# A change to a kernel

A Trainium2 kernel in Tile for eight cores. Each change is traced through the code before it is run; then its result is given, and at the end why.

## The inputs

From the reference program:

~~~python
D_MODEL = 2048
BATCH = 1
SEQ = 512
DEPTH = 1
HEAD_DIM = 128
D_MIX = D_MODEL
GLA_HEADS = D_MIX // 2 // HEAD_DIM
GLA_DK = HEAD_DIM // 2
GLA_DV = HEAD_DIM
GLA_RANK = 16
GLA_TAU = 16.0
GLA_CHUNK = 64
FOX_HEADS = D_MIX // 4 // HEAD_DIM
FOX_BLOCK = 128
MEM_HEADS = 4
MEM_TOKENS = 256
N_OUT_HEADS = GLA_HEADS + FOX_HEADS + MEM_HEADS
D_FF = 4 * D_MODEL
EPS = 1e-6
kernel_name = "hymba_gla_fox_memory_layer"
_drawn_inputs = setup_float32
def setup_float32(seed: int = 0) -> dict:
    key = jax.random.key(0)
    ks = jax.random.split(key, 20)
    n = jax.random.normal
    d_in = sum(_in_widths())
    return {
        "x": n(ks[0], (BATCH, SEQ, D_MODEL), jnp.float32),
        "mem": n(ks[1], (BATCH, MEM_TOKENS, D_MODEL), jnp.float32),
        "attn_norm_g": 1.0 + 0.02 * n(ks[2], (D_MODEL,), jnp.float32),
        "w_in": n(ks[3], (D_MODEL, d_in), jnp.float32) * D_MODEL ** -0.5,
        "gla_a_w2": n(ks[4], (GLA_RANK, GLA_HEADS * GLA_DK), jnp.float32) * GLA_RANK ** -0.5,
        "gla_a_b": 0.5 * n(ks[5], (GLA_HEADS * GLA_DK,), jnp.float32),
        "fox_f_b": 3.0 + 0.5 * n(ks[6], (FOX_HEADS,), jnp.float32),
        "fox_q_norm_g": 1.0 + 0.02 * n(ks[7], (HEAD_DIM,), jnp.float32),
        "fox_k_norm_g": 1.0 + 0.02 * n(ks[8], (HEAD_DIM,), jnp.float32),
        "mem_norm_g": 1.0 + 0.02 * n(ks[9], (D_MODEL,), jnp.float32),
        "w_mem_kv": n(ks[10], (D_MODEL, 2 * MEM_HEADS * HEAD_DIM), jnp.float32) * D_MODEL ** -0.5,
        "mem_q_norm_g": 1.0 + 0.02 * n(ks[11], (HEAD_DIM,), jnp.float32),
        "mem_k_norm_g": 1.0 + 0.02 * n(ks[12], (HEAD_DIM,), jnp.float32),
        "out_norm_g": 1.0 + 0.02 * n(ks[13], (N_OUT_HEADS * HEAD_DIM,), jnp.float32),
        "w_out": n(ks[14], (N_OUT_HEADS * HEAD_DIM, D_MODEL), jnp.float32) * (N_OUT_HEADS * HEAD_DIM) ** -0.5,
        "mlp_norm_g": 1.0 + 0.02 * n(ks[15], (D_MODEL,), jnp.float32),
        "w_up": n(ks[16], (D_MODEL, D_FF), jnp.float32) * D_MODEL ** -0.5,
        "w_down": n(ks[17], (D_FF, D_MODEL), jnp.float32) * D_FF ** -0.5,
    }
def setup_float32(seed=0):
    import zlib
    import numpy as np
    out = dict(_drawn_inputs(seed))
    spreads = {}
    factors = {'attn_norm_g': 2.889,
     'fox_q_norm_g': 8.0,
     'fox_k_norm_g': 8.0,
     'mem_norm_g': 7.567,
     'mem_q_norm_g': 8.0,
     'mem_k_norm_g': 8.0,
     'out_norm_g': 5.206,
     'mlp_norm_g': 9.009}
    for name, (base, spread) in spreads.items():
        noise = np.random.default_rng([zlib.crc32(name.encode()), seed]).standard_normal(out[name].shape)
        drawn = base * np.exp(spread * noise) if base else spread * noise
        out[name] = __import__('jax').numpy.asarray(drawn.astype(out[name].dtype))
    for name, factor in factors.items():
        out[name] = (out[name] * factor).astype(out[name].dtype)
    return out
def setup_inputs():
    return {k: jnp.asarray(v).astype(jnp.bfloat16) for k, v in setup_float32(0).items()}
~~~

## The kernel

This version passes the check below.

~~~python
import numpy as np
import concourse.bass as bass
from concourse import mybir
BF = mybir.dt.bfloat16
F32 = mybir.dt.float32
U8 = mybir.dt.uint8
AF = mybir.ActivationFunctionType
ALU = mybir.AluOpType
AX = mybir.AxisListType
GROUP = [list(range(8))]
EPS = 1e-6
NEG = -1.0e30
def input_shard_spec():
    eight = ("core_a", "core_b", "hbm")
    return {"w_up": (None, eight), "w_down": (None, eight)}
def _tables():
    flags = np.zeros((8, 2), np.float32)
    thr = np.zeros((8, 512), np.float32)
    for c in range(8):
        fox = c < 4
        flags[c] = [float(fox), float(not fox)]
        thr[c] = np.arange(512) if fox else 255.0
    return flags, thr
def kernel(tc, ins, outs):
    import ml_dtypes
    nc = tc.nc
    bf16 = ml_dtypes.bfloat16
    out = outs[0]
    x = ins["x"][0]
    mem = ins["mem"][0]
    w_in = ins["w_in"].rearrange("(k p) c -> p k c", p=128)
    w_mkv = ins["w_mem_kv"].rearrange("(k p) c -> p k c", p=128)
    w_out = ins["w_out"].rearrange("(k p) c -> p k c", p=128)
    w_up = ins["w_up"].rearrange("(k p) c -> p k c", p=128)
    w_dn = ins["w_down"].rearrange("(r f p) c -> p f r c", p=128, r=8)
    flags_np, thr_np = _tables()
    per_core = np.zeros((8, 128, 6), np.float32)
    per_core[:, :, 0:2] = flags_np[:, None, :]
    per_core[:, :, 2:6] = thr_np.reshape(8, 4, 128).transpose(0, 2, 1)
    per_core_d = nc.inline_tensor(per_core, name="hy_core")
    ident_d = nc.inline_tensor(np.eye(128, dtype=np.float32).astype(bf16), name="hy_ident")
    tri_np = (np.arange(128)[:, None] <= np.arange(128)[None, :]).astype(np.float32)
    band_np = tri_np.astype(bf16)
    band_d = nc.inline_tensor(band_np, name="hy_band")
    jj, ii = np.meshgrid(np.arange(128), np.arange(128), indexing="ij")
    keep_np = ((jj // 32 == ii // 32) & (jj <= ii)).astype(np.uint8)
    keep_d = nc.inline_tensor(keep_np, name="hy_keep")
    pid = nc.sync.partition_id()
    pid_pool = nc.gpsimd.partition_id()
    is_mem = pid // 4
    import contextlib
    with contextlib.ExitStack() as st:
        cst = st.enter_context(tc.sbuf_pool(name="cst", bufs=1))
        big = st.enter_context(tc.sbuf_pool(name="big", bufs=1))
        wk = st.enter_context(tc.sbuf_pool(name="wk", bufs=1))
        ps = st.enter_context(tc.psum_pool(name="ps", bufs=6))
        pst = st.enter_context(tc.psum_pool(name="pst", bufs=2))
        def psum(shape, dt=F32, name="mm"):
            return ps.tile(shape, dt, name=name, tag="mm")
        def psum_t(shape, dt=BF, name="tr"):
            return pst.tile(shape, dt, name=name, tag="tr")
        nc.scalar.preload_act_table_set("natural_log_exp_and_others")
        st.enter_context(tc.manual_schedule(engines={mybir.EngineType.PE, mybir.EngineType.SP}))
        wz = wk.tile([128, 512], BF, name="wz", tag="sq")
        nc.vector.memset(wz[:], 0.0)
        pw = psum([128, 512], name="pw")
        def warm(n, pw):
            for _ in range(n):
                nc.tensor.matmul(pw[:], lhsT=wz[:, 0:128], rhs=wz[:], start=True, stop=True)
        warm(4, pw)
        pid_pe = nc.tensor.partition_id()
        koff = (pid_pe // 4) * 512
        warm(4, pw)
        def col(dst, start, n):
            nc.sync.dma_start(out=dst, in_=w_in[:, :, bass.ds(start, n)])
        def unit(name, shape, dt=BF, tag=None):
            return big.tile(shape, dt, name=name, tag=tag or name)
        grow = cst.tile([32, 128], BF, name="grow")
        ident = cst.tile([128, 128], BF, name="ident")
        w2 = cst.tile([16, 128], BF, name="w2")
        ab = cst.tile([128, 1], BF, name="ab")
        for hh in range(2):
            nc.gpsimd.dma_start(out=w2[:, hh * 64:hh * 64 + 64], in_=ins["gla_a_w2"][:, bass.ds(pid_pool * 64, 64)])
            nc.gpsimd.dma_start(out=ab[hh * 64:hh * 64 + 64, :], in_=ins["gla_a_b"][bass.ds(pid_pool * 64, 64)].unsqueeze(1))
        pcore = cst.tile([128, 6], F32, name="pcore")
        nc.gpsimd.dma_start(out=pcore[:], in_=per_core_d[bass.ds(pid_pool, 1), :, :].rearrange("o p c -> (o p) c"))
        fb4 = cst.tile([128, 1], BF, name="fb4")
        nc.gpsimd.dma_start(out=fb4[:], in_=ins["fox_f_b"][bass.ds(pid_pool % 4, 1)].unsqueeze(1).to_broadcast([128, 1]))
        band = cst.tile([128, 128], BF, name="band")
        keep = cst.tile([128, 128], U8, name="keep")
        xr01, xr23, mr01 = [unit(n, [128, 2, 2048]) for n in ("xr01", "xr23", "mr01")]
        xr = [xr01[:, 0], xr01[:, 1], xr23[:, 0], xr23[:, 1]]
        mr = [mr01[:, 0], mr01[:, 1]]
        wp = [unit(f"wp{i}", [128, 2, 16, 128]) for i in range(3)]
        wqk, wq_, wk_, wv_, wgg, wgf = [wp[i // 2][:, i % 2] for i in range(6)]
        wv3 = unit("wv3", [128, 16, 146])
        nc.sync.dma_start(out=xr[0], in_=x[0:128, :])
        nc.sync.dma_start(out=ident[:], in_=ident_d[:, :])
        nc.sync.dma_start(out=grow[0:16, :], in_=ins["attn_norm_g"].rearrange("(k p) -> k p", p=128))
        nc.sync.dma_start(out=grow[16:32, :], in_=ins["mem_norm_g"].rearrange("(k p) -> k p", p=128))
        for b in range(1, 3):
            nc.sync.dma_start(out=xr[b], in_=x[b * 128:(b + 1) * 128, :])
        for kk in range(2):
            nc.sync.dma_start(out=xr[3][:, kk * 1024:(kk + 1) * 1024], in_=x[384:512, kk * 1024:(kk + 1) * 1024])
        for k in (0, 4, 8, 12):
            for i in range(2):
                nc.sync.dma_start(out=wqk[:, k:k + 4, i * 64:i * 64 + 64], in_=w_in[:, k:k + 4, bass.ds(pid * 64 + i * 512, 64)])
        for k in (0, 8):
            nc.sync.dma_start(out=wq_[:, k:k + 8, :], in_=w_in[:, k:k + 8, bass.ds(3088 + pid * 128 + is_mem * 1540, 128)])
        col(wv3[:, :, 128:144], 3072, 16)
        col(wv3[:, :, 144:145], 5136 + (pid % 4), 1)
        for k in (0, 8):
            nc.sync.dma_start(out=wv3[:, k:k + 8, 0:128], in_=w_in[:, k:k + 8, bass.ds(1024 + pid * 128, 128)])
        flags, thr = pcore[:, 0:2], pcore[:, 2:6]
        for b in range(2):
            nc.sync.dma_start(out=mr[b], in_=mem[b * 128:(b + 1) * 128, :])
        hg4 = cst.tile([128, 4], BF, name="hg4")
        for i, n in enumerate(["fox_q_norm_g", "mem_q_norm_g", "fox_k_norm_g", "mem_k_norm_g"]):
            nc.sync.dma_start(out=hg4[:, i:i + 1], in_=ins[n][:].unsqueeze(1))
        with tc.If(pid < 4) as cmp:
            for k in (0, 8):
                nc.sync.dma_start(out=wk_[:, k:k + 8, :], in_=w_in[:, k:k + 8, bass.ds(3600 + pid * 128, 128)])
            col(wv_, 4112 + pid * 128, 128)
        with cmp.Else():
            for k in (0, 8):
                nc.sync.dma_start(out=wk_[:, k:k + 8, :], in_=w_mkv[:, k:k + 8, bass.ds((pid % 4) * 128, 128)])
            nc.sync.dma_start(out=wv_, in_=w_mkv[:, :, bass.ds(512 + (pid % 4) * 128, 128)])
        nc.sync.dma_start(out=band[:], in_=band_d[:, :])
        nc.sync.dma_start(out=keep[:], in_=keep_d[:, :])
        gout = cst.tile([128, 256], BF, name="gout")
        og_g = ins["out_norm_g"]
        nc.sync.dma_start(out=gout[:, 0:128], in_=og_g[bass.ds(pid * 128, 128)].unsqueeze(0).to_broadcast([128, 128]))
        nc.sync.dma_start(out=gout[:, 128:256], in_=og_g[bass.ds(1024 + pid * 128, 128)].unsqueeze(0).to_broadcast([128, 128]))
        col(wgg, 2048 + pid * 128, 128)
        col(wgf, 4624 + pid * 128 + is_mem * 516, 128)
        wo = unit("wo", [128, 16, 256])
        for kb in range(0, 16, 8):
            nc.sync.dma_start(out=wo[:, kb:kb + 8, :], in_=w_out[:, kb:kb + 8, bass.ds(pid * 256, 256)])
        xow = cst.tile([128, 4, 256], BF, name="xow")
        nc.sync.dma_start(out=xow[:], in_=x.rearrange("(b p) d -> p b d", p=128)[:, :, bass.ds(pid * 256, 256)])
        gmc = cst.tile([128, 2], BF, name="gmc")
        for i in range(2):
            nc.sync.dma_start(out=gmc[:, i:i + 1], in_=ins["mlp_norm_g"][bass.ds(pid * 256 + i * 128, 128)].unsqueeze(1))
        wu = unit("wu", [128, 16, 1024])
        for k in [2 * r + i for i in range(2) for r in range(8)][:13]:
            nc.sync.dma_start(out=wu[:, k, :], in_=w_up[:, k, :])
        identf = cst.tile([128, 128], F32, name="identf")
        eps = cst.tile([128, 1], F32, name="eps")
        nc.vector.memset(eps[:], EPS)
        onesb = cst.tile([128, 128], BF, name="onesb")
        nc.vector.memset(onesb[:], 1.0)
        xT = big.tile([128, 16, 1024], BF, name="xT")
        A = cst.tile([128, 4, 128], BF, name="A")
        iot = cst.tile([128, 512], F32, name="iot")
        nc.gpsimd.iota(iot[:], pattern=[[1, 512]], base=0, channel_multiplier=0,
                       allow_small_or_imprecise_dtypes=True)
        rst = cst.tile([128, 8, 64], F32, name="rst")
        nc.gpsimd.memset(rst[:], 1.0)
        nc.gpsimd.memset(rst[:, :, 0:1], 0.0)
        u45 = unit("u45", [128, 2048], F32, "wd3")
        Crow = u45[:, 1536:2048]
        bias = [u45[:, 0:256], u45[:, 256:512], u45[:, 512:896], u45[:, 896:1408]]
        NB = [256, 256, 384, 512]
        for b in range(4):
            nc.gpsimd.tensor_scalar(out=bias[b], in0=iot[:, 0:NB[b]], scalar1=thr[:, b:b + 1], scalar2=NEG, op0=ALU.is_gt, op1=ALU.mult)
        gT = cst.tile([128, 32], F32, name="gT")
        pg = psum_t([128, 32], BF, "pg")
        nc.tensor.transpose(pg[:], grow[:], ident[0:32, 0:32])
        nc.vector.tensor_copy(gT[:], pg[:])
        nc.vector.tensor_copy(identf[:], ident[:])
        ss = cst.tile([128, 8], F32, name="ss")
        junk = wk.tile([128, 2048], BF, name="junk", tag="PT")
        def transposed(src, kk, bank):
            pt = bank([128, 8, 128], BF)
            for k8 in range(8):
                k = kk * 8 + k8
                nc.tensor.transpose(pt[:, k8, :], src[:, k * 128:(k + 1) * 128], ident[:])
            return pt
        def gained(pt, c0, g0, kk, eng, lo=0, hi=8):
            if eng == "v":
                nc.vector.tensor_tensor(
                    out=xT[:, kk * 8 + lo:kk * 8 + hi, c0:c0 + 128], in0=pt[:, lo:hi],
                    in1=gT[:, g0 + kk * 8 + lo:g0 + kk * 8 + hi].unsqueeze(2).to_broadcast([128, hi - lo, 128]), op=ALU.mult)
            else:
                for k8 in range(lo, hi):
                    k = kk * 8 + k8
                    nc.scalar.activation(out=xT[:, k, c0:c0 + 128], in_=pt[:, k8, :], func=AF.Copy,
                                         scale=gT[:, g0 + k:g0 + k + 1])
        def transpose_half(src, c0, g0, kk, eng, bank=psum_t):
            gained(transposed(src, kk, bank), c0, g0, kk, eng)
        def rsqrt_mean(dst, src, d):
            nc.scalar.activation(out=dst, in_=src, func=AF.Ln, scale=1.0 / d, bias=eps[0:src.shape[0], :])
            nc.scalar.activation(out=dst, in_=dst, func=AF.Exp, scale=-0.5)
        def proj(p, w, moving, k0=0, k1=16):
            for k in range(k0, k1):
                nc.tensor.matmul(p[:], lhsT=w[:, k, :], rhs=moving(k), start=(k == 0), stop=(k == 15))
        xmov = lambda k: xT[:, k, 0:512]
        smov = lambda k: xT[:, k, bass.ds(koff, 512)]
        def m_block(b, kk, eng):
            transpose_half(mr[b], 512 + b * 128, 16, kk, eng, psum)
        def square(src, col, eng):
            if eng == "s":
                nc.scalar.activation(out=junk[:], in_=src, func=AF.Square, accum_out=ss[:, col:col + 1])
            else:
                nc.vector.scalar_tensor_tensor(out=junkv[:], in0=src, scalar=1.0, in1=src, op0=ALU.mult, op1=ALU.mult,
                                               accum_out=ss[:, col:col + 1])
        gab = cst.tile([128, 4, 16], BF, name="gab")
        ffc_t = cst.tile([128, 4], F32, name="ffc")
        ffc = ffc_t[:]
        vg = cst.tile([128, 4, 128], BF, name="vg")
        rx = cst.tile([128, 4], F32, name="rx")
        def gv_mm(p, b, k0, k1):
            for k in range(k0, k1):
                nc.tensor.matmul(p[:], lhsT=xT[:, k, b * 128:(b + 1) * 128], rhs=wv3[:, k, 0:145],
                                 start=(k == 0), stop=(k == 15))
        def gv_block(b, p=None):
            if p is None:
                p = psum([128, 145])
                gv_mm(p, b, 0, 8)
            gv_mm(p, b, 8, 16)
            nc.vector.tensor_scalar(out=gab[:, b, :], in0=p[:, 128:144], scalar1=rx[:, b:b + 1], scalar2=None, op0=ALU.mult)
            nc.vector.tensor_scalar(out=ffc_t[:, b:b + 1], in0=p[:, 144:145], scalar1=rx[:, b:b + 1], scalar2=None, op0=ALU.mult)
            nc.scalar.activation(out=vg[:, b, :], in_=p[:, 0:128], func=AF.Copy, scale=rx[:, b:b + 1])
        gq = cst.tile([128, 2], F32, name="gq")
        g2 = cst.tile([128, 2], F32, name="g2")
        for i in range(2):
            nc.gpsimd.tensor_scalar(out=gq[:, i:i + 1], in0=hg4[:, 2 * i:2 * i + 1], scalar1=flags[:, 0:1], scalar2=None, op0=ALU.mult)
            nc.gpsimd.tensor_scalar(out=g2[:, i:i + 1], in0=hg4[:, 2 * i + 1:2 * i + 2], scalar1=flags[:, 1:2], scalar2=None, op0=ALU.mult)
        nc.gpsimd.tensor_tensor(out=gq[:], in0=gq[:], in1=g2[:], op=ALU.add)
        nc.gpsimd.tensor_scalar(out=gq[:, 0:1], in0=gq[:, 0:1], scalar1=128.0 ** -0.5, scalar2=None, op0=ALU.mult)
        abf = cst.tile([128, 1], F32, name="abf")
        nc.gpsimd.tensor_copy(abf[:], ab[:])
        fbf = cst.tile([128, 1], F32, name="fbf")
        nc.gpsimd.tensor_copy(fbf[:], fb4[:])
        qsc = cst.tile([128, 1], F32, name="qsc")
        nc.gpsimd.memset(qsc[0:64, :], 0.125)
        nc.gpsimd.memset(qsc[64:128, :], 1.0)
        sgn = cst.tile([128, 1], F32, name="sgn")
        nc.gpsimd.memset(sgn[0:64, :], 1.0 / 16.0)
        nc.gpsimd.memset(sgn[64:128, :], -1.0 / 16.0)
        Bl = cst.tile([128, 8], F32, name="Bl")
        nc.gpsimd.memset(Bl[0:64, :], 0.0)
        nc.gpsimd.memset(ss[:, 6:8], 0.0)
        kt = cst.tile([64, 2, 8, 2, 32], BF, name="kt")
        nc.gpsimd.memset(kt[:, 1, :, 1, :], 0.0)
        kh = cst.tile([128, 4, 2, 64], BF, name="kh")
        nc.gpsimd.memset(kh[:], 0.0)
        ae = cst.tile([128, 2, 4], F32, name="ae")
        aeb = cst.tile([128, 2, 4, 128], BF, name="aeb")
        u23 = unit("u23", [128, 4, 512], F32, "xr23")
        u01 = unit("u01", [128, 4, 512], F32, "xr01")
        def norm_floor(i, src):
            nc.gpsimd.tensor_scalar(out=ae[:, i, :], in0=src, scalar1=EPS / 16.0, scalar2=128.0 * EPS * EPS, op0=ALU.mult, op1=ALU.add)
            nc.gpsimd.tensor_copy(aeb[:, i], ae[:, i, :].unsqueeze(2).to_broadcast([128, 4, 128]))
        def raw_square(p, tag):
            sq = wk.tile([128, 512], BF, name="sq", tag=tag)
            nc.scalar.activation(out=sq[:], in_=p[:], func=AF.Square)
            return sq
        def raw_norm_sum(sq, i):
            p2 = psum([128, 512])
            nc.tensor.matmul(p2[:], lhsT=onesb[:], rhs=sq[:], start=True, stop=False)
            for b in range(4):
                nc.tensor.matmul(p2[:, b * 128:(b + 1) * 128], lhsT=aeb[:, i, b, :], rhs=ident[:], start=False, stop=(b == 3))
            return p2
        def scaled(p, g, rr, name):
            qn = cst.tile([128, 512], BF, name=name)
            nc.vector.scalar_tensor_tensor(out=qn[:], in0=p[:], scalar=g, in1=rr[:], op0=ALU.mult, op1=ALU.mult)
            return qn
        with tc.manual_schedule(engines={mybir.EngineType.DVE, mybir.EngineType.Activation}):
            transpose_half(xr[0], 0, 0, 0, "v", psum)
            pair = [psum([128, 4, 256], BF, "pair") for _ in range(2)]
            for b in range(2):
                for k8 in range(8):
                    nc.tensor.transpose(pair[k8 // 4][:, k8 % 4, b * 128:b * 128 + 128], xr[b][:, 1024 + k8 * 128:1152 + k8 * 128], ident[:])
                if b == 0:
                    transpose_half(xr[1], 128, 0, 0, "v", psum)
            for k8 in range(8):
                nc.scalar.activation(out=xT[:, 8 + k8, 0:256], in_=pair[k8 // 4][:, k8 % 4, :], func=AF.Copy,
                                     scale=gT[:, 8 + k8:9 + k8])
            transpose_half(xr[2], 256, 0, 0, "v", psum)
            late2 = transposed(xr[2], 1, psum)
            last0 = transposed(xr[3], 0, psum)
            gained(last0, 384, 0, 0, "v", 0, 4)
            gained(late2, 256, 0, 1, "v", 0, 4)
            gained(last0, 384, 0, 0, "s", 4, 8)
            gained(late2, 256, 0, 1, "s", 4, 8)
            transpose_half(xr[3], 384, 0, 1, "v", psum)
            nc.gpsimd.memset(xT[:, :, 768:1024], 0.0)
            nc.gpsimd.memset(A[:], 0.0)
            junkv = unit("junkv", [128, 2048], BF, "oA0")
            for b in range(4):
                square(xr[b], b, "ssvv"[b])
            rsqrt_mean(rx[:], ss[:, 0:4], 2048)
            norm_floor(0, ss[:, 0:4])
            pqk = psum([128, 512])
            warm(1, pqk)
            proj(pqk, wqk, xmov)
            pq = psum_t([128, 512], F32, "pq")
            proj(pq, wq_, xmov, 0, 8)
            proj(pq, wq_, xmov, 8, 16)
            sqq = raw_square(pq, "sq")
            rb = wk.tile([128, 4, 128], F32, name="rb")
            nc.vector.tensor_copy(rb[:], rx[:].unsqueeze(2).to_broadcast([128, 4, 128]))
            pr = psum([128, 512])
            for b in range(4):
                nc.tensor.transpose(pr[:, b * 128:(b + 1) * 128], rb[:, b, :], identf[:])
            Rx = cst.tile([128, 512], F32, name="Rx")
            nc.scalar.copy(Rx[:], pr[:])
            QK = u23[:, 0]
            nc.vector.scalar_tensor_tensor(out=QK, in0=pqk[:], scalar=qsc[:], in1=Rx[:], op0=ALU.mult, op1=ALU.mult)
            pg2 = [psum([128, 145]) for _ in range(2)]
            for b in range(2):
                gv_mm(pg2[b], b, 0, 8)
            gv_block(0, pg2[0])
            square(mr[0], 4, "s")
            gv_block(1, pg2[1])
            square(mr[1], 5, "s")
            m_block(0, 0, "v")
            m_block(0, 1, "v")
            gv_block(2)
            m_block(1, 0, "v")
            m_block(1, 1, "s")
            gv_block(3)
            pk = psum([128, 512])
            proj(pk, wk_, smov, 0, 2)
            pga = psum_t([16, 512], BF, "pga")
            for b in range(4):
                nc.tensor.transpose(pga[:, b * 128:(b + 1) * 128], gab[:, b, :], ident[:])
            gaT = cst.tile([16, 512], BF, name="gaT")
            nc.vector.tensor_copy(gaT[:], pga[:])
            t4 = wk.tile([128, 4], F32, name="lst4")
            lf = cst.tile([128, 4], F32, name="lf")
            nc.scalar.activation(out=t4[:], in_=ffc, func=AF.Abs, bias=fbf[:])
            nc.scalar.activation(out=t4[:], in_=t4[:], func=AF.Exp, scale=-1.0)
            nc.scalar.activation(out=t4[:], in_=t4[:], func=AF.Ln, bias=1.0)
            nc.vector.tensor_scalar(out=lf[:], in0=ffc, scalar1=fbf[:], scalar2=0.0, op0=ALU.add, op1=ALU.min)
            p2q = raw_norm_sum(sqq, 0)
            rrq = wk.tile([128, 512], F32, name="rr", tag="rr")
            nc.scalar.activation(out=rrq[:], in_=p2q[:], func=AF.Ln, scale=1.0 / 128)
            nc.scalar.activation(out=rrq[:], in_=rrq[:], func=AF.Exp, scale=-0.5)
            lfh = cst.tile([128, 4], BF, name="lfh")
            lfl = cst.tile([128, 4], BF, name="lfl")
            nc.vector.tensor_tensor(out=lf[:], in0=lf[:], in1=t4[:], op=ALU.subtract)
            nc.vector.tensor_scalar(out=lf[:], in0=lf[:], scalar1=flags[:, 0:1], scalar2=None, op0=ALU.mult)
            nc.vector.tensor_copy(lfh[:], lf[:])
            nc.vector.tensor_tensor(out=lfl[:], in0=lf[:], in1=lfh[:], op=ALU.subtract)
            lfb = wk.tile([128, 2, 4, 128], BF, name="lfb")
            nc.gpsimd.tensor_copy(lfb[:, 0], lfh[:].unsqueeze(2).to_broadcast([128, 4, 128]))
            nc.gpsimd.tensor_copy(lfb[:, 1], lfl[:].unsqueeze(2).to_broadcast([128, 4, 128]))
            proj(pk, wk_, smov, 2, 6)
            pz = psum([128, 512])
            nc.tensor.matmul(pz[:], lhsT=w2[:], rhs=gaT[:], start=True, stop=True)
            proj(pk, wk_, smov, 6, 12)
            la = u23[:, 1]
            t = wk.tile([128, 512], F32, name="lst")
            nc.scalar.activation(out=t[:], in_=pz[:], func=AF.Abs, bias=abf[:])
            nc.scalar.activation(out=t[:], in_=t[:], func=AF.Exp, scale=-1.0)
            nc.scalar.activation(out=t[:], in_=t[:], func=AF.Ln, bias=1.0)
            qn = scaled(pq, gq[:, 0:1], rrq, "qn")
            nc.vector.tensor_scalar(out=la, in0=pz[:], scalar1=abf[:], scalar2=0.0, op0=ALU.add, op1=ALU.min)
            nc.vector.tensor_tensor(out=la, in0=la, in1=t[:], op=ALU.subtract)
            pc = psum([128, 512])
            for b in range(4):
                for hl in range(2):
                    nc.tensor.matmul(pc[:, b * 128:b * 128 + 128], lhsT=lfb[:, hl, b, :], rhs=band[:],
                                     start=(b == 0 and hl == 0), stop=(b == 3 and hl == 1))
            proj(pk, wk_, smov, 12, 16)
            nc.scalar.copy(Crow[:, 0:128], pc[:, 0:128])
            skk = raw_square(pk, "vT")
            for b in range(1, 4):
                nc.scalar.activation(out=Crow[:, b * 128:b * 128 + 128], in_=pc[:, b * 128:b * 128 + 128], func=AF.Identity,
                                     bias=Crow[:, b * 128 - 1:b * 128])
            rkv = cst.tile([128, 4], F32, name="rkv")
            sk4 = cst.tile([128, 4], F32, name="sk4")
            nc.gpsimd.tensor_scalar(out=rkv[:], in0=ss[:, 4:8], scalar1=flags[:, 1:2], scalar2=None, op0=ALU.mult)
            nc.gpsimd.tensor_scalar(out=sk4[:], in0=ss[:, 0:4], scalar1=flags[:, 0:1], scalar2=None, op0=ALU.mult)
            nc.gpsimd.tensor_tensor(out=sk4[:], in0=sk4[:], in1=rkv[:], op=ALU.add)
            norm_floor(1, sk4[:])
            def gate_mm(w, b, p, k0=0, k1=16):
                for k in range(k0, k1):
                    nc.tensor.matmul(p, lhsT=xT[:, k, b * 128:(b + 1) * 128], rhs=w[:, k, :], start=(k == 0), stop=(k == 15))
            def sigmoid(dst, src):
                nc.scalar.activation(out=dst, in_=src, func=AF.Exp, scale=-1.0)
                nc.scalar.activation(out=dst, in_=dst, func=AF.Ln, bias=1.0)
                nc.scalar.activation(out=dst, in_=dst, func=AF.Exp, scale=-1.0)
            ssum = cst.tile([128, 4], F32, name="ssum")
            PT = wk.tile([128, 4, 512], BF, name="PT")
            P = [wk.tile([128, NB[b]], BF, name=f"P{b}") for b in range(4)]
            so = cst.tile([128, 2, 4], F32, name="so")
            fo = cst.tile([128, 2, 4], F32, name="fo")
            junk2 = wk.tile([128, 128], BF, name="junk2")
            og = [cst.tile([128, 4, 128], BF, name=f"og{j}") for j in range(2)]
            oT = [cst.tile([128, 512], BF, name=f"oT{j}") for j in range(2)]
            hs = wk.tile([128, 4, 128], F32, name="hs", tag="qs")
            sg = wk.tile([128, 4, 128], F32, name="sg", tag="rr")
            h1 = wk.tile([128, 4, 128], F32, name="h1", tag="lfb")
            AG = "R p c -> S p R c"
            def half(t, th):
                return t[:, :, th * 256:(th + 1) * 256]
            def gate_one(b):
                nc.vector.tensor_scalar(out=h1[:, b], in0=pgf[b][:], scalar1=rx[:, b:b + 1], scalar2=-44.0, op0=ALU.mult, op1=ALU.max)
            def gate_sig(b):
                sigmoid(h1[:, b], h1[:, b])
            def gain_one(b):
                nc.vector.tensor_tensor(out=h1[:, b], in0=h1[:, b], in1=gout[:, 128:256], op=ALU.mult)
            pl = {}
            def scores(b):
                pl[b] = psum([128, NB[b]], name="pl")
                nc.tensor.matmul(pl[b][:], lhsT=qn[:, b * 128:(b + 1) * 128], rhs=kn[:, 0:NB[b]], start=True, stop=True)
            def softmax(b):
                Lg = wk.tile([128, NB[b]], F32, name="L", tag=("rb", "lfb2", "rr2", "L")[b])
                nm = wk.tile([128, 1], F32, name="nm", tag=f"nm{b}")
                nc.vector.tensor_tensor_reduce(out=Lg[:], in0=pl[b][:], in1=bias[b], scale=-1.0, scalar=3.0e38,
                                               op0=ALU.add, op1=ALU.min, accum_out=nm[:])
                nc.scalar.activation(out=P[b][:], in_=Lg[:], func=AF.Exp, scale=-1.0, bias=nm[:], accum_out=ssum[:, b:b + 1])
            def probs_mm(b):
                pp = psum_t([128, 4, 128])
                for j in range(NB[b] // 128):
                    nc.tensor.transpose(pp[:, j, :], P[b][:, j * 128:(j + 1) * 128], ident[:])
                return pp
            def probs_evac(b, pp):
                nb = NB[b] // 128
                nc.vector.tensor_copy(PT[:, 0:nb, b * 128:(b + 1) * 128], pp[:, 0:nb, :])
            pgg = [psum([128, 2, 128], name="pgg")]
            gate_mm(wgg, 0, pgg[0][:, 0])
            p2k = raw_norm_sum(skk, 1)
            gate_mm(wgg, 1, pgg[0][:, 1])
            pgg.append(psum([128, 2, 128], name="pgg"))
            gate_mm(wgg, 2, pgg[1][:, 0])
            gate_mm(wgg, 3, pgg[1][:, 1])
            Bc = u23[:, 2].rearrange("p (c t) -> p c t", c=8)
            nc.vector.tensor_tensor_scan(out=u23[:, 2], data0=rst[:].rearrange("p c t -> p (c t)"),
                                         data1=la, initial=0.0, op0=ALU.mult, op1=ALU.add)
            nc.vector.tensor_copy(Bl[64:128, :], Bc[64:128, :, 63])
            B32 = u23[:, 2].rearrange("p (c s t) -> p (c s) t", c=8, s=2)
            D1 = u01[:, 0].rearrange("p (a t) -> p a t", a=16)
            D2 = u01[:, 1].rearrange("p (a t) -> p a t", a=8)
            D3 = u23[:, 3, 0:256].rearrange("p (a t) -> p a t", a=8)
            E1 = u01[:, 2].rearrange("p (a t) -> p a t", a=16)
            E2 = u01[:, 3].rearrange("p (a t) -> p a t", a=8)
            E3 = u23[:, 3, 256:512].rearrange("p (a t) -> p a t", a=8)
            QKc = u23[:, 0].rearrange("p (c s t) -> p c s t", c=8, s=2)
            qt = cst.tile([64, 512], BF, name="qt")
            P2 = cst.tile([128, 512], BF, name="P2")
            decb = cst.tile([64, 64, 7], F32, name="decb", tag="rst")
            dec = cst.tile([64, 8], F32, name="dec")
            def decayed_mask(b):
                nc.gpsimd.tensor_tensor(out=bias[b], in0=bias[b], in1=Crow[:, 0:NB[b]], op=ALU.subtract)
            with tc.manual_schedule(engines={mybir.EngineType.Pool}):
                nc.vector.tensor_tensor(out=D1, in0=B32, in1=B32[:, :, 15:16].to_broadcast([128, 16, 32]), op=ALU.subtract)
                nc.vector.tensor_scalar(out=D1, in0=D1, scalar1=-1280.0, scalar2=1280.0, op0=ALU.max, op1=ALU.min)
                nc.gpsimd.tensor_tensor(out=D2, in0=Bc, in1=Bl[:].unsqueeze(2).to_broadcast([128, 8, 64]), op=ALU.subtract)
                nc.vector.tensor_tensor(out=D3[64:128], in0=Bc[64:128, :, 0:32],
                                        in1=Bc[64:128, :, 47:48].to_broadcast([64, 8, 32]), op=ALU.subtract)
                for b in range(2):
                    nc.vector.tensor_scalar(out=hs[:, b], in0=pgg[0][:, b], scalar1=rx[:, b:b + 1], scalar2=None, op0=ALU.mult)
                decayed_mask(0)
                decayed_mask(1)
                nc.gpsimd.memset(decb[:, :, 0:1], 0.0)
                rrk = wk.tile([128, 512], F32, name="rr", tag="rr2")
                nc.scalar.activation(out=rrk[:], in_=p2k[:], func=AF.Ln, scale=1.0 / 128)
                nc.scalar.activation(out=E1, in_=D1, func=AF.Exp, scale=sgn[:])
                nc.scalar.activation(out=rrk[:], in_=rrk[:], func=AF.Exp, scale=-0.5)
                nc.scalar.activation(out=E2, in_=D2, func=AF.Exp, scale=sgn[:])
                nc.scalar.activation(out=E3[64:128], in_=D3[64:128], func=AF.Exp, scale=-1.0 / 16.0)
                nc.scalar.activation(out=dec[:], in_=Bc[0:64, :, 63], func=AF.Exp, scale=1.0 / 16.0)
                nc.vector.tensor_tensor(out=qt[:], in0=u23[0:64, 0], in1=u01[0:64, 2], op=ALU.mult)
                kn = scaled(pk, gq[:, 1:2], rrk, "kn")
                nc.vector.tensor_tensor(out=P2[:], in0=QK, in1=u01[:, 3], op=ALU.mult)
                nc.vector.tensor_tensor(out=kt[:, 0].rearrange("p c s t -> p (c s t)"), in0=u23[64:128, 0], in1=u01[64:128, 2], op=ALU.mult)
                decayed_mask(2)
                nc.gpsimd.tensor_copy(decb[:, :, 1:7], dec[:, 1:7].unsqueeze(1).to_broadcast([64, 64, 6]))
                nc.gpsimd.tensor_tensor(out=kt[:, 1, :, 0, :], in0=QKc[64:128, :, 0, :], in1=E3[64:128], op=ALU.mult)
                for b in range(2, 4):
                    nc.scalar.activation(out=hs[:, b], in_=pgg[b // 2][:, b % 2], func=AF.Copy, scale=rx[:, b:b + 1])
                nc.gpsimd.tensor_scalar(out=hs[:], in0=hs[:], scalar1=-44.0, scalar2=None, op0=ALU.max)
                decayed_mask(3)
                scores(0)
                scores(1)
                scores(2)
                scores(3)
                pkh = psum_t([128, 4, 64])
                for b in range(4):
                    nc.tensor.transpose(pkh[:, b, :], P2[64:128, b * 128:(b + 1) * 128], ident[64:128, 64:128])
                pv = psum([128, 512], name="pv")
                proj(pv, wv_, smov, 0, 2)
                for par in range(2):
                    nc.scalar.copy(kh[par * 64:par * 64 + 64, :, par, :], pkh[par * 64:par * 64 + 64])
                for b in range(3):
                    softmax(b)
                sigmoid(sg[:], hs[:])
                pkv = [psum([64, 64, 7], name="pkv") for _ in range(2)]
                for c in range(7):
                    for vh in range(2):
                        nc.tensor.matmul(pkv[vh][:, :, c], lhsT=kh[:, c // 2, c % 2, :],
                                         rhs=vg[:, c // 2, vh * 64:vh * 64 + 64], start=True, stop=True)
                pA = [psum([128, 4, 128], name="pA") for _ in range(2)]
                for s in range(2):
                    for b in range(4):
                        nc.tensor.matmul(pA[s][:, b, :], lhsT=kt[:, s, 2 * b:2 * b + 2].rearrange("p c s t -> p (c s t)"),
                                         rhs=qt[:, b * 128:(b + 1) * 128], start=True, stop=True)
                St = cst.tile([64, 2, 64, 7], BF, name="St")
                for vh in range(2):
                    nc.vector.tensor_tensor_scan(out=St[:, vh].rearrange("p v c -> p (v c)"), data0=decb[:].rearrange("p v c -> p (v c)"),
                                                 data1=pkv[vh][:].rearrange("p v c -> p (v c)"), initial=0.0, op0=ALU.mult, op1=ALU.add)
                nc.gpsimd.tensor_tensor(out=hs[:], in0=hs[:], in1=gout[:, 0:128].unsqueeze(1).to_broadcast([128, 4, 128]), op=ALU.mult)
                nc.gpsimd.tensor_tensor(out=sg[:], in0=sg[:], in1=hs[:], op=ALU.mult)
            nc.vector.copy_predicated(A[:], keep[:].unsqueeze(1).to_broadcast([128, 4, 128]), pA[0][:])
            for c0 in (0, 64):
                nc.vector.tensor_copy(A[c0:c0 + 32, :, c0 + 32:c0 + 64], pA[1][c0:c0 + 32, :, c0 + 32:c0 + 64])
            softmax(3)
            proj(pv, wv_, smov, 2, 8)
            for b in range(2):
                probs_evac(b, probs_mm(b))
            proj(pv, wv_, smov, 8, 12)
            va = cst.tile([128, 4, 128], BF, name="va")
            def values():
                pvt = psum_t([128, 4, 128])
                for b in range(4):
                    nc.tensor.transpose(pvt[:, b, :], vT[:, b * 128:(b + 1) * 128], ident[:])
                nc.vector.tensor_tensor(out=va[:], in0=pvt[:], in1=rkv[:].unsqueeze(2).to_broadcast([128, 4, 128]), op=ALU.mult)
            def attend(th):
                pa = psum([128, 2, 128], name="pa")
                for b in (2 * th, 2 * th + 1):
                    nb = NB[b] // 128
                    for j in range(nb):
                        nc.tensor.matmul(pa[:, b % 2, :], lhsT=PT[:, j, b * 128:(b + 1) * 128], rhs=va[:, j, :],
                                         start=(j == 0), stop=(j == nb - 1))
                return pa
            def head_squares(pa, th):
                for b in (2 * th, 2 * th + 1):
                    nc.scalar.activation(out=junk2[:], in_=pa[:, b % 2, :], func=AF.Square, accum_out=so[:, 1, b:b + 1])
            def head_floor(th):
                sl = slice(2 * th, 2 * th + 2)
                f = fo[:, 1, sl]
                nc.vector.scalar_tensor_tensor(out=f, in0=ssum[:, sl], scalar=128.0 * EPS, in1=ssum[:, sl], op0=ALU.mult, op1=ALU.mult)
                nc.vector.tensor_tensor(out=f, in0=f, in1=so[:, 1, sl], op=ALU.add)
            def head_root(th):
                f = fo[:, 1, 2 * th:2 * th + 2]
                nc.scalar.activation(out=f, in_=f, func=AF.Ln, scale=1.0 / 128)
                nc.scalar.activation(out=f, in_=f, func=AF.Exp, scale=-0.5)
            def gated(pa, th):
                for b in (2 * th, 2 * th + 1):
                    nc.vector.scalar_tensor_tensor(out=og[1][:, b], in0=pa[:, b % 2, :], scalar=fo[:, 1, b:b + 1], in1=h1[:, b],
                                                   op0=ALU.mult, op1=ALU.mult)
            po = psum([128, 4, 128], name="po")
            for b in range(4):
                for r0, n in ((0, 64), (64, 64)) if b == 0 else ((0, 128),):
                    nc.tensor.matmul(po[r0:r0 + n, b, :], lhsT=A[:, b, r0:r0 + n], rhs=vg[:, b, :], start=True, stop=(n == 64 and r0 == 0))
                for par in range(2):
                    c = 2 * b + par
                    for vh in range(2):
                        if c:
                            nc.tensor.matmul(po[par * 64:par * 64 + 64, b, vh * 64:vh * 64 + 64],
                                             lhsT=P2[0:64, c * 64:c * 64 + 64], rhs=St[:, vh, :, c - 1],
                                             start=False, stop=(vh == 1))
            for b in range(4):
                nc.scalar.activation(out=junk2[:], in_=po[:, b, :], func=AF.Square, accum_out=so[:, 0, b:b + 1])
            rsqrt_mean(fo[:, 0, :], so[:, 0, :], 128)
            for b in range(2, 4):
                probs_evac(b, probs_mm(b))
            proj(pv, wv_, smov, 12, 16)
            vT = wk.tile([128, 512], BF, name="vT", tag="sq")
            nc.scalar.copy(vT[:], pv[:])
            rsqrt_mean(rkv[:], sk4[:], 2048)
            for b in range(4):
                nc.vector.scalar_tensor_tensor(out=og[0][:, b], in0=po[:, b, :], scalar=fo[:, 0, b:b + 1], in1=sg[:, b],
                                               op0=ALU.mult, op1=ALU.mult)
            pgf = [psum([128, 128], name="pgf") for _ in range(2)]
            gate_mm(wgf, 0, pgf[0][:], 0, 13)
            values()
            gate_mm(wgf, 0, pgf[0][:], 13, 16)
            ph = {}
            def warm_w_out(th):
                for i in range(2):
                    ph[i, th] = psum([128, 256], name="ph")
                    for b in range(2):
                        nc.tensor.matmul(ph[i, th][:, b * 128:(b + 1) * 128], lhsT=xow[:, 2 * th + b, i * 128:(i + 1) * 128],
                                         rhs=ident[:], start=(b == 0), stop=False)
            def w_out_part(i, th, j):
                for r in range(8):
                    nc.tensor.matmul(ph[i, th][:], lhsT=wo[:, j * 8 + r, i * 128:(i + 1) * 128],
                                     rhs=oA[j][:, r, th * 256:(th + 1) * 256], start=False, stop=(j == 1 and r == 7))
            oA = [unit(f"oA{j}", [128, 8, 512]) for j in range(2)]
            with tc.collective(replica_groups=GROUP, shared_outs=[oA[0][:], oA[1][:]], sems=4) as cc:
                sm = cc.sems
                def send_attended(th):
                    pt = psum_t([128, 256])
                    for b in (2 * th, 2 * th + 1):
                        nc.tensor.transpose(pt[:, (b % 2) * 128:(b % 2) * 128 + 128], og[1][:, b, :], ident[:])
                    nc.vector.tensor_copy(oT[1][:, th * 256:(th + 1) * 256], pt[:])
                    inc = cc.remote_dma_broadcast_einops(half(oA[1], th), oT[1][:, th * 256:(th + 1) * 256], remote_sem=sm[1 + 2 * th], repeat=AG)
                    cc.wait_inc(sm[1 + 2 * th], inc, acquire=[half(oA[1], th)])
                pt = psum_t([128, 512])
                for b in range(4):
                    nc.tensor.transpose(pt[:, b * 128:(b + 1) * 128], og[0][:, b, :], ident[:])
                for th in range(2):
                    ts = slice(th * 256, th * 256 + 256)
                    nc.scalar.copy(oT[0][:, ts], pt[:, ts])
                    inc = cc.remote_dma_broadcast_einops(half(oA[0], th), oT[0][:, ts], remote_sem=sm[2 * th], repeat=AG)
                    cc.wait_inc(sm[2 * th], inc, acquire=[half(oA[0], th)])
                gate_mm(wgf, 1, pgf[1][:])
                gate_one(0)
                gate_sig(0)
                pa = [attend(th) for th in range(2)]
                head_squares(pa[0], 0)
                gate_one(1)
                gate_sig(1)
                nc.vector.tensor_copy(wu[:, 11:16:2, 0], oT[0][:, 256:259])
                for k in (11, 13, 15):
                    nc.sync.dma_start(out=wu[:, k, :], in_=w_up[:, k, :])
                pgf += [psum([128, 128], name="pgf") for _ in range(2)]
                gate_mm(wgf, 2, pgf[2][:])
                gate_mm(wgf, 3, pgf[3][:])
                gain_one(0)
                head_floor(0)
                head_root(0)
                head_squares(pa[1], 1)
                gain_one(1)
                gate_one(2)
                gate_sig(2)
                gated(pa[0], 0)
                head_floor(1)
                head_root(1)
                gate_one(3)
                gate_sig(3)
                warm_w_out(0)
                send_attended(0)
                gain_one(2)
                gain_one(3)
                gated(pa[1], 1)
                w_out_part(0, 0, 0)
                w_out_part(1, 0, 0)
                warm_w_out(1)
                send_attended(1)
                w_out_part(0, 1, 0)
                w_out_part(1, 1, 0)
        hT = cst.tile([128, 2, 512], BF, name="hT", tag="Rx")
        hsq = wk.tile([128, 2, 512], BF, name="hsq", tag="rb")
        late = unit("late", [128, 16384], BF, "xT")
        hA = [late[:, i * 4096:(i + 1) * 4096].rearrange("p (r t) -> p r t", r=8) for i in range(2)]
        gmf = cst.tile([128, 2], F32, name="gmf")
        nc.gpsimd.tensor_copy(gmf[:], gmc[:])
        ssl = cst.tile([128, 4], F32, name="ssl")
        ssA = cst.tile([128, 8, 4], F32, name="ssA")
        h = cst.tile([128, 2, 512], BF, name="h", tag="aeb")
        hq = unit("hq", [128, 4, 2, 128], F32, "wo")
        wd = [unit(f"wd{g}", [128, 2, 8, 256], BF, f"wp{g}" if g < 3 else "wd3") for g in range(4)]
        def load_wd(g, after):
            nc.vector.tensor_copy(wd[g][:, :, 0, 0], after)
            for f in range(2):
                nc.sync.dma_start(out=wd[g][:, f], in_=w_dn[:, 2 * g + f])
        with tc.collective(replica_groups=GROUP, shared_outs=[hA[0], hA[1]], sems=4) as cc:
            sm = cc.sems
            for th in range(2):
                ts = slice(th * 256, (th + 1) * 256)
                for i in range(2):
                    w_out_part(i, th, 1)
                    nc.vector.tensor_scalar(out=hT[:, i, ts], in0=ph[i, th][:], scalar1=gmf[:, i:i + 1], scalar2=None, op0=ALU.mult)
                    inc = cc.remote_dma_broadcast_einops(half(hA[i], th), hT[:, i, ts], remote_sem=sm[2 * th + i], repeat=AG)
                    cc.wait_inc(sm[2 * th + i], inc, acquire=[half(hA[i], th)])
                    nc.scalar.activation(out=hsq[:, i, ts], in_=ph[i, th][:], func=AF.Square)
                for i in range(2):
                    nc.scalar.copy(h[:, i, ts], ph[i, th][:])
        load_wd(0, hT[:, 1, 510:512])
        uA = [late[:, 8192:12288], late[:, 12288:16384]]
        uA += [unit(f"uA{k}", [128, 4096], BF, t)[:] for k, t in enumerate(("oA0", "oA1", "xr01", "xr23", "mr01", "wv3"))]
        uA = [t.rearrange("p (r f t) -> p r f t", r=8, f=2) for t in uA]
        us = [cst.tile([128, 2, 256], BF, name=f"us{k}", tag=t)
              for k, t in enumerate(("vg", "A", "gaT", "qt", "P2", "kn", "qn", "va"))]
        with tc.collective(replica_groups=GROUP, shared_outs=uA + [ssA[:]], sems=9) as cc:
            sm = cc.sems
            def row_sums():
                pss = psum_t([128, 4], F32)
                for b in range(4):
                    for i in range(2):
                        nc.tensor.matmul(pss[:, b:b + 1], lhsT=hsq[:, i, b * 128:(b + 1) * 128], rhs=onesb[:, 0:1],
                                         start=(i == 0), stop=(i == 1))
                nc.vector.tensor_copy(ssl[:], pss[:])
                inc = cc.remote_dma_broadcast_einops(ssA[:], ssl[:], remote_sem=sm[8], repeat=AG)
                cc.wait_inc(sm[8], inc, acquire=[ssA[:]])
            def own_columns(i):
                pt = psum_t([128, 4, 128], name="phq")
                for b in range(4):
                    nc.tensor.transpose(pt[:, b, :], h[:, i, b * 128:(b + 1) * 128], ident[:])
                nc.scalar.copy(hq[:, :, i, :], pt[:])
            def up_part(p, th, f, i):
                for r in range(8):
                    nc.tensor.matmul(p[:], lhsT=wu[:, 2 * r + i, f * 128:(f + 1) * 128],
                                     rhs=hA[i][:, r, th * 256:(th + 1) * 256],
                                     start=(i == 0 and r == 0), stop=(i == 1 and r == 7))
            for th in range(2):
                pu = {}
                for f in range(8):
                    slot = th * 4 + f // 2
                    for ff in (range(4) if th == 0 and f == 0 else [f]):
                        if ff not in pu:
                            pu[ff] = psum([128, 256], name="pu")
                            up_part(pu[ff], th, ff, 0)
                    up_part(pu[f], th, f, 1)
                    rl = wk.tile([128, 256], F32, name=f"rl{f % 2}", tag=("sq", "vT")[f % 2])
                    nc.scalar.activation(out=rl[:], in_=pu[f][:], func=AF.Relu)
                    nc.vector.tensor_tensor(out=us[slot][:, f % 2], in0=rl[:], in1=rl[:], op=ALU.mult)
                    if f % 2:
                        inc = cc.remote_dma_broadcast_einops(uA[slot].rearrange("p r f t -> p r (f t)"),
                                                             us[slot][:].rearrange("p f t -> p (f t)"),
                                                             remote_sem=sm[slot], repeat=AG)
                        cc.wait_inc(sm[slot], inc, acquire=[uA[slot]])
                    if th == 0 and f == 2:
                        row_sums()
                    if th == 0 and f in (4, 6):
                        own_columns(f // 2 - 2)
                    if th == 0 and f in (1, 3, 5):
                        load_wd((f + 1) // 2, us[slot][:, 1, 254:256])
        r2 = cst.tile([128, 4], F32, name="r2")
        nc.vector.reduce_sum(out=r2[:], in_=ssA[:].rearrange("p r b -> p b r"), axis=AX.X)
        nc.vector.tensor_scalar(out=r2[:], in0=r2[:], scalar1=1.0 / 2048, scalar2=EPS, op0=ALU.mult, op1=ALU.add)
        nc.vector.reciprocal(r2[:], r2[:])
        Fb = unit("F", [128, 4, 2048], BF, "wu")
        fin = [cst.tile([128, 256], BF, name=f"fin{b}", tag=t) for b, t in enumerate(("kh", "kt", "St", "finx"))]
        with tc.collective(replica_groups=GROUP, shared_outs=[Fb[:]], sems=7) as cc:
            sm = cc.sems
            for b in range(4):
                p = psum([128, 256], name="py")
                for g in range(4):
                    for r in range(8):
                        for f in range(2):
                            nc.tensor.matmul(p[:], lhsT=uA[(b // 2) * 4 + g][:, r, f, (b % 2) * 128:(b % 2) * 128 + 128],
                                             rhs=wd[g][:, f, r, :], start=(g == 0 and r == 0 and f == 0),
                                             stop=(g == 3 and r == 7 and f == 1))
                nc.vector.scalar_tensor_tensor(out=fin[b][:], in0=p[:], scalar=r2[:, b:b + 1],
                                               in1=hq[:, b].rearrange("p i c -> p (i c)"), op0=ALU.mult, op1=ALU.add)
                for p0, n, s in [(0, 128, b)] if b < 3 else [(32 * q, 32, 3 + q) for q in range(4)]:
                    part = Fb[p0:p0 + n, b, :]
                    inc = cc.remote_dma_broadcast_einops(part, fin[b][p0:p0 + n, :], remote_sem=sm[s], repeat="R p c -> S p (R c)")
                    cc.wait_inc(sm[s], inc, acquire=[part])
                    nc.sync.dma_start(out=out[0, b * 128 + p0:b * 128 + p0 + n, :], in_=part)
~~~

## The check

Each version is built for the chip and then run in the instruction-level simulator with its race detector on. The run must end, and the outputs must be finite and agree with the reference within bounds. A version can fail by a data race, a semaphore race, a deadlock, NaN or inf, wrong values, a read of memory that it has not written, or a refusal by the build. The simulator fills memory that was never written with NaN and refuses most reads of bytes that still belong to an earlier tile. Tile gives a tile its slot at its first write; tiles of one tag take their slots in the order in which the code first writes them, while other ready work may be reordered; a deadlock over slots is found when the kernel is built.

## Change 1, to the kernel above

~~~diff
--- before.py
+++ after.py
@@ -196,8 +196,26 @@
                 nc.tensor.matmul(p[:], lhsT=w[:, k, :], rhs=moving(k), start=(k == 0), stop=(k == 15))
         xmov = lambda k: xT[:, k, 0:512]
         smov = lambda k: xT[:, k, bass.ds(koff, 512)]
-        def m_block(b, kk, eng):
-            transpose_half(mr[b], 512 + b * 128, 16, kk, eng, psum)
+        def transposed_into(pt, src, kk):
+            for k8 in range(8):
+                k = kk * 8 + k8
+                nc.tensor.transpose(pt[:, k8, :], src[:, k * 128:(k + 1) * 128], ident[:])
+        def key_step(mem_part, fox_part, b):
+            pt = [psum([128, 8, 128], BF, "mt") for _ in range(2)] if b is not None else []
+            for p in pt:
+                nc.tensor.transpose(p[:, 0, 0:32], onesb[0:32, :], ident[0:32, 0:32])
+            with tc.If(pid_pe < 4) as cmp:
+                for k in range(*fox_part):
+                    nc.tensor.matmul(pk[:], lhsT=wk_[:, k, :], rhs=xT[:, k, 0:512], start=False, stop=(k == 15))
+            with cmp.Else():
+                if b is not None:
+                    for kk in range(2):
+                        transposed_into(pt[kk], mr[b], kk)
+                else:
+                    for k in range(*mem_part):
+                        nc.tensor.matmul(pk[:, 0:256], lhsT=wk_[:, k, :], rhs=xT[:, k, 512:768], start=False, stop=(k == 15))
+            for kk in range(len(pt)):
+                gained(pt[kk], 512 + b * 128, 16, kk, "vv" [kk] if b == 0 else "vs"[kk])
         def square(src, col, eng):
             if eng == "s":
                 nc.scalar.activation(out=junk[:], in_=src, func=AF.Square, accum_out=ss[:, col:col + 1])
@@ -315,14 +333,11 @@
             square(mr[0], 4, "s")
             gv_block(1, pg2[1])
             square(mr[1], 5, "s")
-            m_block(0, 0, "v")
-            m_block(0, 1, "v")
             gv_block(2)
-            m_block(1, 0, "v")
-            m_block(1, 1, "s")
             gv_block(3)
             pk = psum([128, 512])
-            proj(pk, wk_, smov, 0, 2)
+            nc.tensor.matmul(pk[:], lhsT=A[:, 0], rhs=A[:].rearrange("p b c -> p (b c)"), start=True, stop=False)
+            key_step(0, (0, 5), 0)
             pga = psum_t([16, 512], BF, "pga")
             for b in range(4):
                 nc.tensor.transpose(pga[:, b * 128:(b + 1) * 128], gab[:, b, :], ident[:])
@@ -347,10 +362,10 @@
             lfb = wk.tile([128, 2, 4, 128], BF, name="lfb")
             nc.gpsimd.tensor_copy(lfb[:, 0], lfh[:].unsqueeze(2).to_broadcast([128, 4, 128]))
             nc.gpsimd.tensor_copy(lfb[:, 1], lfl[:].unsqueeze(2).to_broadcast([128, 4, 128]))
-            proj(pk, wk_, smov, 2, 6)
+            key_step(1, (5, 9), 1)
             pz = psum([128, 512])
             nc.tensor.matmul(pz[:], lhsT=w2[:], rhs=gaT[:], start=True, stop=True)
-            proj(pk, wk_, smov, 6, 12)
+            key_step((0, 7), (9, 13), None)
             la = u23[:, 1]
             t = wk.tile([128, 512], F32, name="lst")
             nc.scalar.activation(out=t[:], in_=pz[:], func=AF.Abs, bias=abf[:])
@@ -364,7 +379,7 @@
                 for hl in range(2):
                     nc.tensor.matmul(pc[:, b * 128:b * 128 + 128], lhsT=lfb[:, hl, b, :], rhs=band[:],
                                      start=(b == 0 and hl == 0), stop=(b == 3 and hl == 1))
-            proj(pk, wk_, smov, 12, 16)
+            key_step((7, 16), (13, 16), None)
             nc.scalar.copy(Crow[:, 0:128], pc[:, 0:128])
             skk = raw_square(pk, "vT")
             for b in range(1, 4):
~~~

### Trace

1. The diff, hunk by hunk.
 - Hunk 1 removes `m_block`. It adds `transposed_into` and `key_step`. These touch two PSUM tiles named "mt" (tag "mm", `[128, 8, 128]` BF, one 2 KiB bank each), `onesb`, `ident`, `pk`, `wk_`, `xT` and a branch on `pid_pe`.
 - Hunk 2 removes four `m_block` calls and `proj(pk, wk_, smov, 0, 2)`. It adds a starting matmul of `A` with `A` into `pk`, then `key_step(0, (0, 5), 0)`.
 - Hunk 3 replaces `proj(..., 2, 6)` and `proj(..., 6, 12)` by `key_step(1, (5, 9), 1)` and `key_step((0, 7), (9, 13), None)`.
 - Hunk 4 replaces `proj(..., 12, 16)` by `key_step((7, 16), (13, 16), None)`.

2. Names and operands in `key_step`. `pk` is a local of the enclosing function, assigned before the first call. `onesb` is filled by `nc.vector.memset(onesb[:], 1.0)` before the calls. `ident` is loaded early on the sync queue. The transpose `nc.tensor.transpose(p[:, 0, 0:32], onesb[0:32, :], ident[0:32, 0:32])` takes `[32, 128]` to `[128, 32]`, BF in and BF out, the same form as the `pg` transpose. Its output is an even, dense run of 32 elements at the start of a bank, so every pair fills an aligned word. The operands are legal.

3. The starting matmul: `lhsT=A[:, 0]` is `[128, 128]`, and `rhs=A[:]` flattens to 512 columns. Who writes `A` first? `nc.gpsimd.memset(A[:], 0.0)` stands before it, and `copy_predicated` into `A` comes later. The product is 0 over all 512 columns, with `start=True`. The Trainium skill's PSUM page states that this clears the bank's written bits and that the matmul then sets them on its columns. Every later `start=False` matmul into `pk` therefore adds onto 0.

4. Are the k ranges complete? On cores 0 to 3 the first branch runs (0,5), (5,9), (9,13), (13,16): all of 0 to 15, once each, over `xT[:, k, 0:512]`. On cores 4 to 7 calls one and two run transposes only, then (0,7) and (7,16) run over `xT[:, k, 512:768]` into `pk[:, 0:256]`. The `mem_part` integers 0 and 1 are never unpacked, because `b is not None` there. Columns 256:512 stay 0 on the memory cores, where the old code multiplied the zeros of `xT[:, :, 768:1024]`. The sums are equal.

5. Order of `xT[:, :, 512:768]` on the memory cores: `gained` for b=0 and b=1 comes in calls one and two, and the matmuls into `pk` that read it come in calls three and four. Tile sees the write and the read and orders them. Closed.

6. Can slots of tag "mm" deadlock? First writes run: gv 2, gv 3, `pk`, mt0, mt1, `p2q`, mt0', mt1', `pz`, `pc`. `pk` holds one of six slots until `kn`, leaving five. Each mt tile is read by `gained` within its own call, on DVE or ACT, ahead of any tile that needs the slot next. `p2q` is read by the `rrq` Ln, queued before the second call's ACT work. No reader stands behind a writer that needs its slot, so no cycle appears.

7. Which bytes of mt are written, per core? Take call one, b=0. On every core the loop `for p in pt:` writes `p[:, 0, 0:32]`: 64 bytes per partition of 2048. Then `with tc.If(pid_pe < 4)`.
 - Core 4 takes `Else`: `transposed_into(pt[0], mr[0], 0)` writes k8 = 0, 1, ..., 7, all 1024 columns; `pt[1]` likewise with kk=1.
 - Core 0 takes the If arm: five matmuls into `pk`, and nothing into `pt`.

 So on core 0, 992 of 1024 columns of each mt tile remain unwritten by that tile.

8. Who reads them? After the branch, outside it, on every core: `gained(pt[kk], 512 + b * 128, 16, kk, ...)`, with lo=0 and hi=8. For kk=0, engine "v": one DVE `tensor_tensor` with `in0=pt[:, 0:8]`, that is all 1024 columns. On core 0 it reads columns 32 to 1023 of a bank that this tile never filled there.

9. Could those bytes be the tile's own by some other line? No other write to mt is printed. All six slots of "mm" were in use earlier by `pw`, `pair`, the transposes of `xr`, `pqk`, `pr` and the `[128, 145]` tiles, so the leftover bytes belong to such earlier tiles. The 32-column transpose claims the slot outside the branch, but it covers only 64 bytes per partition. The check refuses most reads of bytes that still belong to an earlier tile. This suspicion does not close.

10. Would the values matter if the read were let through? On cores 0 to 3 `koff` is 0, so `smov` reads `xT[:, k, 0:512]`, and `key_step` reads 0:512 as well. The result in columns 512:768 is never consumed there. Outputs would then stay right, although fp32 leftovers reread as bf16 could carry NaN patterns. The read itself is still what the check looks at.

11. Second call, b=1: the same shape. On cores 0 to 3 only 64 bytes per partition are written. `gained` reads all of `pt[0]` on DVE, and `pt[1]` on ACT column block by column block. In the ACT part, k8=0 reads 32 written and 96 unwritten columns, and k8=1 to 7 read only unwritten ones. It is the same fault again, met later.

12. The other moved waits: `square(mr[0], 4, "s")` and `square(mr[1], 5, "s")` stay where they were. On fox cores the transposes of `mr` are skipped, which only removes readers. The branch holds PE work only and compares a PE register. The printed lines show no unordered access.

13. Weighing. Slots, accumulation and k ranges hold. One fault stands: on cores 0 to 3 the evacuation reads two mt banks of which only 32 columns were written. It is met on every schedule, first at the DVE `tensor_tensor` of call one for kk=0. Should the tracking accept a tile once its slot is claimed, the values would be unused and, NaN patterns aside, the version would pass, which is the remaining doubt. The forecast is a refused read of another tile's bytes.

Verdict before the run: it reads memory that it has not written, or goes out of bounds (chance of passing: 17 in 100).

### Result

The version read memory that it had not written, or went out of bounds.

~~~text
concourse.bass_interp.WorkerFailure: Worker process crashed during simulation: 1 (exit code 1), 2 (exit code 1), 3 (exit code 1), 4 (exit code 1)
Worker 1 raised RuntimeError: Attempt to read data for psum tensor mt_510 (id: 19) accessed memory that's potentially conflicting with
- mm_379 (line 59, id: 11)
(The other workers' errors are in this exception's `raised`, and on stderr.)
~~~

## Trying a fix

Steps 7 to 9 found it. Worker 1 refuses the read of `mt_510` (id 19), whose unwritten columns still conflict with `mm_379` (line 59, id 11). The `pid_pe < 4` arm must write every column of both tiles; this shared helper mends step 11's second call too.

~~~diff
--- before.py
+++ after.py
@@ -206,4 +206,7 @@
                 nc.tensor.transpose(p[:, 0, 0:32], onesb[0:32, :], ident[0:32, 0:32])
             with tc.If(pid_pe < 4) as cmp:
+                for p in pt:
+                    for k8 in range(8):
+                        nc.tensor.transpose(p[:, k8, :], onesb[:], ident[:])
                 for k in range(*fox_part):
                     nc.tensor.matmul(pk[:], lhsT=wk_[:, k, :], rhs=xT[:, k, 0:512], start=False, stop=(k == 15))
~~~

Eight transposes of 128 columns fill all 1024 columns of each tile on cores 0 to 3, as the other arm does on cores 4 to 7. The fox cores then store finite gains in `xT[:, :, 512:768]`, which they never consume. No tile or slot is added. The 16 extra transposes per call bring little ordering risk; what remains is a fault on the memory cores, or a later one, that the first refusal hid. Chance of passing: 83 in 100.

The patched version passed the check.

The pass confirms that filling all 1024 columns of both tiles removes the refused read and leaves none in either call; the patched version was not run on a chip. It gives up a part of the change: cores 0 to 3 again issue 16 transposes in each of these calls. By the code no output uses what they write, so on these cores they only satisfy the check's rule on reads. "The `pid_pe < 4` arm must write every column" is too strong: the loop `for p in pt:` before the branch could write them on every core.

## Why change 1 failed

What decides is the check's own rule, which shows in the message: most reads of bytes that still belong to an earlier tile are refused, this one among them. In the passing kernel the same `gained` was safe, because `transposed` ran unconditionally and wrote all eight blocks.

By the code a chip would not be harmed (not run): leftovers would land in `xT[:, k, 512:768]`, which cores 0 to 3 never read. `koff` is 0 there, and `xmov`, `gv_mm` and `gate_mm` stay below 512.

The trace in hindsight. The forecast was right. Steps 7 to 9 decided it, and their counts agree: 8 × 128 × 2 = 2048 bytes, 32 × 2 = 64 written, 1024 − 32 = 992 columns unwritten. The result settles the doubt left in step 13: claiming the slot by a partial write does not satisfy the check. Step 9's earlier tile is confirmed as one of default name "mm", so neither `pw` nor `pair`. Step 10 holds as an argument from the code. Step 6 on slots holds: a deadlock over slots is found when the kernel is built, and this version was built and failed only in simulation. The patched version passed, so the first refusal hid no fault besides the repeat that step 11 names, and steps 3 to 5 on sums and order hold in the run.

To carry over. When a tile's full write moves into one arm of a branch while its reader stays after the join, count on the other arm's cores the bytes written against the bytes read; a small write that claims the slot covers only its own columns.
